# A change to a kernel

A Trainium2 kernel in raw Bass. Each change is traced through the code before it is run; then its result is given, and at the end why.

## The inputs

From the reference program:

~~~python
D_MODEL = 2048
BATCH = 1
SEQ = 512
DEPTH = 1
GRID_W = 64
ROPE_THETA = 10000.0
Q_BLOCK = 128
RMS_EPS = 1e-6
MLA_HEADS = 8
MLA_Q_RANK = 512
MLA_KV_RANK = 256
MLA_NOPE_DIM = 128
MLA_ROPE_DIM = 64
MLA_V_DIM = 128
GQA_HEADS = 8
GQA_KV_HEADS = 2
GQA_HEAD_DIM = 128
GQA_GROUP = GQA_HEADS // GQA_KV_HEADS
N_EXPERTS = 16
EC_CAPACITY = 2
EXPERT_FF = 1024
IN_WIDTHS = (
    MLA_Q_RANK,
    MLA_KV_RANK,
    MLA_ROPE_DIM,
    GQA_HEADS * GQA_HEAD_DIM,
    GQA_KV_HEADS * GQA_HEAD_DIM,
    GQA_KV_HEADS * GQA_HEAD_DIM,
    D_MODEL,
    D_MODEL,
)
IN_COLS = sum(IN_WIDTHS)
IN_SPLITS = tuple(int(s) for s in np.cumsum(IN_WIDTHS)[:-1])
kernel_name = "hybrid_mla_gqa_axial_ec_moe_encoder"
_drawn_inputs = setup_inputs
def setup_inputs(seed: int = 0) -> dict:
    key = jax.random.key(seed)
    ks = jax.random.split(key, 24)
    f32 = jnp.float32
    L = DEPTH
    def w(k, shape, fan_in):
        return jax.random.normal(k, shape, f32) * (fan_in ** -0.5)
    def gain(k, shape):
        return 1.0 + 0.02 * jax.random.normal(k, shape, f32)
    return {
        "x": jax.random.normal(ks[0], (BATCH, SEQ, D_MODEL), f32),
        "c": jax.random.normal(ks[1], (BATCH, D_MODEL), f32),
        "w_ada": w(ks[2], (L, D_MODEL, 6 * D_MODEL), D_MODEL),
        "b_ada": 0.02 * jax.random.normal(ks[3], (L, 6 * D_MODEL), f32),
        "g_mix": gain(ks[4], (L, D_MODEL)),
        "w_in": w(ks[5], (L, D_MODEL, IN_COLS), D_MODEL),
        "g_cq": gain(ks[6], (L, MLA_Q_RANK)),
        "g_ckv": gain(ks[7], (L, MLA_KV_RANK)),
        "w_uq": w(ks[8], (L, MLA_Q_RANK, MLA_HEADS * (MLA_NOPE_DIM + MLA_ROPE_DIM)), MLA_Q_RANK),
        "w_ukv": w(ks[9], (L, MLA_KV_RANK, MLA_HEADS * (MLA_NOPE_DIM + MLA_V_DIM)), MLA_KV_RANK),
        "g_qn": gain(ks[10], (L, GQA_HEAD_DIM)),
        "g_kn": gain(ks[11], (L, GQA_HEAD_DIM)),
        "w_br_a": w(ks[12], (L, MLA_HEADS * MLA_V_DIM, D_MODEL), MLA_HEADS * MLA_V_DIM),
        "w_br_b": w(ks[13], (L, GQA_HEADS * GQA_HEAD_DIM, D_MODEL), GQA_HEADS * GQA_HEAD_DIM),
        "w_out": w(ks[14], (L, D_MODEL, D_MODEL), D_MODEL),
        "g_ffn": gain(ks[15], (L, D_MODEL)),
        "w_router": w(ks[16], (L, D_MODEL, N_EXPERTS), D_MODEL),
        "w_e_gate": w(ks[17], (L, N_EXPERTS, D_MODEL, EXPERT_FF), D_MODEL),
        "w_e_up": w(ks[18], (L, N_EXPERTS, D_MODEL, EXPERT_FF), D_MODEL),
        "w_e_down": w(ks[19], (L, N_EXPERTS, EXPERT_FF, D_MODEL), EXPERT_FF),
        "g_final": gain(ks[20], (D_MODEL,)),
    }
def setup_inputs(seed=0):
    import zlib
    import numpy as np
    out = dict(_drawn_inputs(seed))
    spreads = {}
    factors = {'g_mix': 6.085,
     'g_cq': 8.0,
     'g_ckv': 8.0,
     'g_qn': 8.0,
     'g_kn': 7.905,
     'g_ffn': 2.917,
     'g_final': 2.875}
    for name, (base, spread) in spreads.items():
        noise = np.random.default_rng([zlib.crc32(name.encode()), seed]).standard_normal(out[name].shape)
        drawn = base * np.exp(spread * noise) if base else spread * noise
        out[name] = __import__('jax').numpy.asarray(drawn.astype(out[name].dtype))
    for name, factor in factors.items():
        out[name] = (out[name] * factor).astype(out[name].dtype)
    return out
~~~

## The kernel

This version passes the check below. Parts that the changes do not touch are left out, as marked.

~~~python
import math
from contextlib import ExitStack
import numpy as np
import concourse.bass as bass
from concourse import mybir
P = 128
D = 2048
S = 512
T = S // P
KD = D // P
QR, KVR, ROPE, DH = 512, 256, 64, 128
HM, HG, KVG = 8, 8, 2
# ... lines 13 to 16 left out
W = 512
# ... lines 18 to 35 left out
G_BR = G_GATE + 32
G_OUT = G_BR + 32
G_EXP = G_OUT + 16
PAIRS = NE // 2
ROWS = 2
KG = KD // ROWS
# ... lines 42 to 47 stand in the diff
    half = ROPE // 2
    freqs = (np.float32(10000.0) ** (-np.arange(half, dtype=np.float32) / np.float32(half))).astype(np.float32)
    def tables(pos):
        a = pos.astype(np.float32)[:, None] * freqs[None, :]
        return np.cos(a).astype(np.float32), np.sin(a).astype(np.float32)
    t = np.arange(S)
    c1, s1 = tables(t)
    cr, sr = tables(t // 64)
    cc, sc = tables(t % 64)
    k = np.zeros((P, C_END), np.float32)
    k[:, C_ID:C_ID + P] = np.eye(P)
    k[:, C_FOLD:C_FOLD + 64] = np.concatenate([np.eye(64), np.eye(64)])
    k[:, C_IOTA:C_IOTA + 64] = np.arange(1, 65)[None, :]
    k[:, C_TRI:C_END] = np.triu(np.ones((P, P)))
# ... lines 62 to 69 left out
def encoder_block(nc, x, c, w_ada, b_ada, g_mix, w_in, g_cq, g_ckv, w_uq, w_ukv, g_qn, g_kn,
                  w_br_a, w_br_b, w_out, g_ffn, w_router, w_e_gate, w_e_up, w_e_down, g_final,
                  consts, sig_gates, out):
# ... lines 73 to 84 left out
    w_router_v = w_router[0].rearrange("(k p j) n -> p k j n", p=P, j=ROWS)
    w_gate_v = w_e_gate[0].rearrange("e (k p j) n -> k p e (j n)", p=P, j=ROWS)
    w_up_v = w_e_up[0].rearrange("e (k p j) n -> k p e (j n)", p=P, j=ROWS)
    w_down_v = w_e_down[0].rearrange("e (k p j) n -> k p e (j n)", p=P, j=DJ)
    w_down_last_v = w_e_down[0].rearrange("e (k p j) n -> k e p j n", p=P, j=2 * ROWS)
    sig_v = sig_gates.rearrange("(m p) s -> p m s", p=P)
# ... lines 91 to 97 stand in the diff
        base = {}
        for name, size in sizes.items():
            base[name] = start
            start += size
        base["AB"], sizes["AB"] = base["A"], sizes["A"] + sizes["B"]
        def at(region, offset, name, shape, dt=F32):
            size = 4 * math.prod(shape[1:])
            assert offset + size <= sizes[region], (name, offset, size)
            return nc.alloc_sbuf_tensor_at(name, shape, dt, offset=base[region] + offset)
        stage = at("ring", 0, "stage", [P, NSTAGE, 2, W])
        w_hi = at("ring", 32 * KB, "w_hi", [P, NSPLIT, 2, W], F32R)
        w_lo = at("ring", 40 * KB, "w_lo", [P, NSPLIT, 2, W], F32R)
        ada_tile = at("ada", 0, "ada_tile", [P, NADA, ADA_W])
        ada_acc = at("ada", 16 * KB, "ada_acc", [P, ADA_W])
        sil32 = at("ada", 16 * KB, "sil32", [P, KD, 32])
        zeros = at("ada", 18 * KB, "zeros", [P, W])
        sh_tile = at("B", 13 * KB, "sh_tile", [P, 4, ADA_W])
        sh_tiles = [sh_tile[:, i, :] for i in range(4)] + [ada_tile[:, i, :] for i in range(NADA)]
        sh_acc = [at("B", (29 + 4 * i) * KB, f"sh_acc{i}", [P, ADA_W]) for i in range(2)]
        sc_rows = at("B", 0, "sc_rows", [P, W])
        wq = at("ada", 0, "wq", [P, 2, 4, 256])
        wkv = at("ada", 8 * KB, "wkv", [P, 2, 2, 256])
        q_stage = at("ada", 0, "q_stage", [P, T, DH])
        k_stage = at("ada", 2 * KB, "k_stage", [P, T, DH])
        cqT = at("ada", 12 * KB, "cqT", [P, 4, S])
        gt_row = at("ada", 0, "gt_row", [P, D])
        sel = at("ada", 8 * KB, "sel", [P, T, 2, CAP])
        selT = at("ada", 10 * KB, "selT", [P, S], F32R)
        h2T = at("ada", 12 * KB, "h2T", [P, 2, S])
        w_rt = at("ada", 16 * KB, "w_rt", [P, KD, NE])
        tri = at("ada", 10 * KB, "tri", [P, P])
        over = at("ada", 10 * KB + 512, "over", [P, T, 2, NE])
        limits = at("ada", 11 * KB, "limits", [NE, 2, P])
        w_rta = at("ada", 18 * KB, "w_rta", [P, KD, NE])
        shiftT = at("ada", 17 * KB, "shiftT", [NE, P])
        shift_row = at("ada", 17 * KB + 512, "shift_row", [P, NE])
# ... lines 134 to 145 left out
        diag1 = [at("A", (16 + 2 * i) * KB, f"diag1_{i}", [P, 4, P]) for i in range(4)]
        affT = at("A", 0, "affT", [64, S // 2])
        work = at("A", KB, "work", [64, 2, S // 2])
        top = at("A", 3 * KB, "top", [64, CAP])
        top_rev = at("A", 3 * KB + 256, "top_rev", [32, CAP])
        top_all = at("A", 3 * KB + 512, "top_all", [32, CAP])
        top_le = at("A", 3 * KB + 768, "top_le", [32, CAP])
        keep = at("A", 4 * KB, "keep", [P, T, NE])
# ... lines 154 to 162 stand in the diff
        mT = at("B", 0, "mT", [P, KD, S])
        x1 = at("B", 5 * KB, "x1", [P, T, D])
        probs1 = at("B", 0, "probs1", [P, T, S])
        xT = at("C", 0, "xT", [P, KD, S])
        junk = at("A", 32 * KB, "junk", [P, D])
        cor_tile = [at("C", 6656 * i, f"cor_tile{i}", [P, 4, HALF]) for i in range(NCOR)]
        cor_rows = at("C", 20 * KB, "cor_rows", [P, 2, HALF])
        zjunk = at("C", 24 * KB, "zjunk", [P, W])
        sh32 = at("C", 30 * KB, "sh32", [P, KD, 32])
        sig = at("C", 0, "sig", [P, 4, S])
        rope_kc = at("C", 8 * KB, "rope_kc", [P, T, 32])
        rope_ks = at("C", 8 * KB + 512, "rope_ks", [P, T, 32])
        rope_gc = at("C", 9 * KB, "rope_gc", [P, T, 2, 32])
        rope_gs = at("C", 10 * KB, "rope_gs", [P, T, 2, 32])
        g_qk = [at("C", 11 * KB + 512 * i, f"g_qk{i}", [P, 2, 2, 32]) for i in range(2)]
        rope_q = [at("C", (12 + i) * KB, f"rope_q{i}", [P, T, 2, 32]) for i in range(4)]
        rope_k = [at("C", (16 + i) * KB, f"rope_k{i}", [P, T, 2, 32]) for i in range(4)]
        r_q = [at("C", (20 + 2 * i) * KB, f"r_q{i}", [P, HG, 2, 32]) for i in range(4)]
        r_k = [at("C", (20 + i) * KB, f"r_k{i}", [P, T, 2, 32]) for i in range(4)]
        r_kr = [at("C", 24 * KB + 512 * i, f"r_kr{i}", [P, T, 32]) for i in range(4)]
        kr2 = at("C", 30 * KB, "kr2", [P, T, P])
        probs0 = at("C", 0, "probs0", [P, T, S])
        pT = at("C", 8 * KB, "pT", [P, 2, S])
        qn = at("C", 12 * KB, "qn", [P, S])
        qr = at("C", 14 * KB, "qr", [P, S])
        kn = at("C", 16 * KB, "kn", [P, S])
        v_sb = at("C", 18 * KB, "v_sb", [P, 2, T, DH])
        krT = at("C", 22 * KB, "krT", [P, S])
        ckvT = at("C", 24 * KB, "ckvT", [P, 2, S])
        sg_in = at("C", 0, "sg_in", [P, 2, 4, S])
        m_tmp = at("C", 16 * KB, "m_tmp", [P, S])
        diag0 = at("C", 18 * KB, "diag0", [P, 4, P])
        junk3 = at("C", 20 * KB, "junk3", [P, W])
        xn = at("C", 0, "xn", [P, T, D])
        gf_row = at("C", 0, "gf_row", [P, D])
        probs = [probs0, probs1]
        small_at = [0]
        def small(name, shape, dt=F32):
            o = small_at[0]
            small_at[0] += (4 * math.prod(shape[1:]) + 31) // 32 * 32
            return at("small", o, name, shape, dt)
        ident = small("ident", [P, P])
        iota = small("iota", [P, 64])
        qtab = small("qtab", [P, S])
        ones = small("ones", [P, P])
        modcol = small("modcol", [P, 96])
        bcol = small("bcol", [P, 96])
        pcol = small("pcol", [P, 54])
        siluc = small("siluc", [P, 16])
        a1 = small("a1", [P, KD])
        ssq = small("ssq", [P, 16])
        rstd = small("rstd", [P, 16])
        unused = small("unused", [P, 1])
        ssq2 = small("ssq2", [P, T, 4])
        zssq = small("zssq", [P, 16, T])
        zr = small("zr", [P, 16, T])
        eps_c = small("eps_c", [P, 1])
        nmax = small("nmax", [P, 2, 8])
        rsum = small("rsum", [P, 2, 8])
        aff = small("aff", [P, T, 2 * NE])
        zcol = small("zcol", [P, T * NE])
        slots = small("slots", [P, T, NE + 2])
        lmx = small("lmx", [P, 8])
        val = small("val", [P, 1])
        limit = small("limit", [32, 2])
        prow = at("B", 32 * KB, "prow", [54, P])
        brow = at("B", 32 * KB + 512, "brow", [96, P])
        ffn_rows = at("B", 33 * KB, "ffn_rows", [3 * KG, P, ROWS])
        bank = [ctx.enter_context(nc.psum_tensor(f"bank{i}", [P, W], F32)) for i in range(8)]
        def sem(name):
            return ctx.enter_context(nc.semaphore(name))
# ... lines 234 to 240 stand in the diff
        ada_done, ada_col_done, ada_col_ready = sem("ada_done"), sem("ada_col_done"), sem("ada_col_ready")
        act_seq, dve_seq = sem("act_seq"), sem("dve_seq")
        a1_ready = sem("a1_ready")
        std_ready, rstd_ready, xn_ready = sem("std_ready"), sem("rstd_ready"), sem("xn_ready")
        xT_done, xT_act, xT_dve = sem("xT_done"), sem("xT_act"), sem("xT_dve")
        h32_ready, hT_hi_ready, hT_lo_ready = sem("h32_ready"), sem("hT_hi_ready"), sem("hT_lo_ready")
# ... lines 247 to 263 left out
        diag_ready, row_done, row_ready = sem("diag_ready"), sem("row_done"), sem("row_ready")
        mT_ready, m_hi, m_lo, x1_in, x1_ready = sem("mT_ready"), sem("m_hi"), sem("m_lo"), sem("x1_in"), sem("x1_ready")
        sq2_seq, shift_done, shift_ready, wrta_ready, h2T_act = (
            sem("sq2_seq"), sem("shift_done"), sem("shift_ready"), sem("wrta_ready"), sem("h2T_act"))
        choice_ready, choice_done = sem("choice_ready"), sem("choice_done")
        wr_in, std2_ready, rstd2_ready, xn2_ready = sem("wr_in"), sem("std2_ready"), sem("rstd2_ready"), sem("xn2_ready")
# ... lines 270 to 275 stand in the diff
            sem("gather_done"), sem("xg_ready"), sem("sgm_ready"), sem("silu_ready"), sem("he_ready"))
# ... lines 277 to 283 stand in the diff
                return m % 4, sh_full[m % 4], 16 * (m // 4) + 16
            turn, i = (m - KD) // 8, (m - KD) % 8
            if i < 4:
                return i, sh_full[i], 16 * (KD // 4 + turn) + 16
            return i, ada_full[i - 4], 16 * (SC_USES - 2 + turn) + 16
        block = ctx.enter_context(nc.Block())
# ... lines 290 to 295 left out
        def _(sp):
            def load_chunk(n, c, src):
                sp.wait_ge(lo_ready, n + 1)
                width = src.shape[2]
                sp.dma_start(stage[:, c % NSTAGE, :, 0:width], src).then_inc(stage_full[c % NSTAGE], 16)
            def load_ada(m, k, r):
                sp.wait_ge(ada_done, m + 1)
                sp.dma_start(ada_tile[:, k % NADA, :], w_ada_v[:, k, ds(r * ADA_W, ADA_W)]).then_inc(ada_full[k % NADA], 16)
            for row, n, src in ((32, 16, c[0]), (0, 16, g_mix[0]), (16, 16, g_ffn[0]), (48, 4, g_cq[0]), (52, 2, g_ckv[0])):
                sp.dma_start(prow[row:row + n, :], src.rearrange("(k p) -> k p", p=P)).then_inc(rows_in, 16)
# ... lines 306 to 312 stand in the diff
                sp.dma_start(dst[:, :], consts[:, a:b]).then_inc(consts_in, 16)
            sc_count, sh_count = [0], [0]
            def load_scale(n):
                for _ in range(n):
                    m = sc_count[0]
                    sc_count[0] += 1
# ... lines 319 to 323 left out
            def load_shift(n):
                for _ in range(n):
# ... lines 326 to 331 left out
                    elif m >= KD + 4:
                        sp.wait_ge(sc_used, 32)
                    elif m >= 4:
# ... lines 335 to 392 left out
            def load_tables():
                sp.wait_ge(cor_added, 8)
                for dst, a, b in ((rope_kc, C_KC, C_KS), (rope_ks, C_KS, C_GC)):
                    sp.dma_start(dst[:, :, :], consts[:, a:b].rearrange("p (t f) -> p t f", t=T)).then_inc(tab_in, 16)
                for dst, a, b in ((rope_gc, C_GC, C_GS), (rope_gs, C_GS, C_GS + 256)):
                    sp.dma_start(dst[:, :, :, :], consts[:, a:b].rearrange("p (t h f) -> p t h f", t=T, h=2)).then_inc(tab_in, 16)
                for dst, g in zip(g_qk, (g_qn, g_kn)):
                    sp.dma_start(dst[:, :, :, :].rearrange("p r x d -> p (r x d)"), g[0].partition_broadcast(P)).then_inc(tab_in, 16)
# ... lines 401 to 448 left out
            sp.dma_start(w_rt[:, :, :].rearrange("p (k j) n -> p k j n", j=ROWS), w_router_v).then_inc(wr_in, 16)
            sp.dma_start(tri[:, :], consts[:, C_TRI:C_END]).then_inc(wr_in, 16)
            for t in range(T):
                sp.wait_ge(m_lo, min(KD, 4 * t + 7))
                sp.dma_start(x1[:, t, :], x_v[:, t, :]).then_inc(x1_in, 16)
            with sp.Fori(1, 4) as j:
                for c8 in range(8):
# ... lines 456 to 462 stand in the diff
                elif stage_of == 2 and last_pair:
                    jd, u = 2 + (g - KG // 2) // 2, g % 2
                    dst = slot[:, :, :].rearrange("p j (i n) -> p (j i) n", n=W)
                    src = w_down_last_v[u, 2 * p + e, :, :, jd * W:(jd + 1) * W]
# ... lines 467 to 483 stand in the diff
                    sp.wait_ge(e_used, EC * p + cc - NSLOT + 1)
                    load_expert_chunk(p, cc, False)
            for cc in range(EC):
# ... lines 487 to 493 stand in the diff
                    sp.dma_start(out_v[:, t, half * 2 * W:(half + 1) * 2 * W], res[t][:, half * 2 * W:(half + 1) * 2 * W])\
                        .then_inc(stored, 16)
            sp.wait_ge(stored, 16 * 2 * T)
        @block.tensor
# ... lines 498 to 505 stand in the diff
                last = nc.tensor.transpose(bank[5][:, 160 + 3 * KG * j:160 + 3 * KG * (j + 1)], ffn_rows[:, :, j], ident[0:3 * KG, 0:3 * KG])
            last.then_inc(cols_done, 1)
            def ada_columns(i, done, count, ada_acc=ada_acc, by_rows=False):
                ada_rows = ada_acc[:, :].rearrange("q (k p j) -> q k p j", p=P, j=ROWS)
                pe.wait_ge(done, count)
                pe.wait_ge(ada_col_ready, i + 1)
                for i in range(8):
                    piece = ada_rows[:, i // ROWS, :, i % ROWS] if by_rows else ada_acc[:, i * P:(i + 1) * P]
                    last = mm(bank[7][:, i:i + 1], piece, ones[:, 0:1], start=True, stop=True)
# ... lines 515 to 519 left out
            def dense_block(n0, g0, chunks, k0, act_hi, act_lo, weights_stationary, ready=None, ready_from=0, before=None, free_from=None):
                for cc in range(chunks):
# ... lines 522 to 527 left out
                    for b in range(4):
# ... lines 529 to 531 left out
                        for i, (a, w) in enumerate(passes):
                            if b == 0 and i == 2:
                                pe.wait_ge(lo_ready, n0 + cc + 1 + NSTAGE)
                            for kk in range(2):
# ... lines 536 to 538 left out
                                if weights_stationary:
                                    last = mm(bank[b][:, :], w[:, s, kk, b * P:(b + 1) * P], a[:, k, :], start=first, stop=end)
                                else:
                                    last = mm(bank[b][:, :], a[:, k, b * P:(b + 1) * P], w[:, s, kk, :], start=first, stop=end)
                        if b == 3:
                            last.then_inc(chunk_used, 1)
                        elif cc == chunks - 1:
                            last.then_inc(acc_done, 1)
            for t in range(T):
                pe.wait_ge(xn_ready, t + 1)
                for i in range(4):
                    if t:
                        pe.wait_ge((xT_act, xT_dve)[i // 2], 2 * (t - 1) + i % 2 + 1)
                    for kk in range(4):
                        k = 4 * i + kk
                        last = nc.tensor.transpose(bank[i][:, kk * P:(kk + 1) * P], x_sb[:, t, k * P:(k + 1) * P], ident[:, :])
                    last.then_inc(xT_done, 1)
            pe.wait_ge(consts_in, 16 * 2)
            def scale_unit(q, u):
# ... lines 558 to 560 left out
                for j in range(4):
# ... lines 562 to 564 left out
                    last = mm(bank[7][32 * j:32 * j + 32, :], sil32[:, 4 * u + j, :], tile, start=u == 0, stop=u == 3)
                last.then_inc(sc_used, 2)
            def scale_columns(q):
                pe.wait_ge(sc_rows_ready, q + 1)
                for i in range(4):
                    last = mm(bank[7][:, i:i + 1], sc_rows[:, i * P:(i + 1) * P], ones[:, 0:1], start=True, stop=True)
                last.then_inc(sc_col_done, 1)
            def latent_chunk(n, between):
# ... lines 573 to 576 left out
                for b in range(4):
# ... lines 578 to 581 left out
                    elif b < 3:
# ... lines 583 to 585 left out
                    for i, (a, w) in enumerate([(hT_hi, w_hi), (hT_lo, w_hi), (hT_hi, w_lo)]):
                        if b == 0 and i == 2:
                            pe.wait_ge(lo_ready, N_Z + n + 1 + NSTAGE)
                        for kk in range(2):
                            first = cc == 0 and i == 0 and kk == 0 and not (second and b != 2)
                            end = cc == 7 and i == 2 and kk == 1 and not (second and b < 2)
                            for acc, w0, w1 in parts:
                                last = mm(acc, a[:, 2 * cc + kk, b * P:(b + 1) * P], w[:, s, kk, w0:w1], start=first, stop=end)
                    if b == 3:
                        last.then_inc(chunk_used, 1)
                    elif cc == 7:
                        last.then_inc(acc_done, 1)
            for b in (4, 5):
                mm(bank[b][:, :], ident[:, :], zeros[:, :], start=True, stop=False)
# ... lines 600 to 616 left out
            def correction(cc):
# ... lines 618 to 622 left out
                for j in range(4):
                    last = mm(bank[4 + half][32 * j:32 * j + 32, 0:HALF], sh32[:, 4 * u + j, :], cor_tile[cc % NCOR][:, j, :],
                              start=u == 0, stop=u == 3)
                last.then_inc(cor_used, 1)
            def correction_rows(cc):
                if cc == 0:
                    pe.wait_ge(cor_rows_ready, 2)
                    for half, b in ((0, 6), (1, 4)):
                        mm(bank[b][:, 0:HALF], ones[:, :], cor_rows[:, half, :], start=True, stop=True).then_inc(cor_done, 1)
# ... lines 632 to 644 left out
            for i in range(7):
                if i >= 4:
                    pe.wait_ge(pro_ready, i - 3)
                for t in range(T):
                    src = kr2[:, t, :] if i == 6 else zc[:, t, i * P:(i + 1) * P]
                    last = nc.tensor.transpose(bank[4 + i % 4][:, t * P:(t + 1) * P], src, ident[:, :])
                last.then_inc(pro_done, 1)
            def project_mla(H, b, use):
                pe.wait_ge(hw_full[b], 64 * use)
                pe.wait_ge(v_ready, H + 1)
                for k in range(4):
                    last = mm(bank[5][:, :], wq[:, b, k, P:2 * P], cqT[:, k, :], start=k == 0, stop=k == 3)
                last.then_inc(qr_done, 1)
                pe.wait_ge(o_lo, H + 1)
                for k in range(4):
                    last = mm(bank[4][:, :], wq[:, b, k, 0:P], cqT[:, k, :], start=k == 0, stop=k == 3)
                last.then_inc(qn_done, 1)
                pe.wait_ge(qr_ready, H + 1)
                for t in range(T):
                    for k in range(2):
                        last = mm(bank[5][:, t * P:(t + 1) * P], ckvT[:, k, t * P:(t + 1) * P], wkv[:, b, k, P:2 * P],
# ... lines 666 to 668 left out
                for k in range(2):
                    last = mm(bank[4][:, :], wkv[:, b, k, 0:P], ckvT[:, k, :], start=k == 0, stop=k == 1)
                last.then_inc(kn_done, 1)
            def scores_mla(H):
                for qb in range(4):
                    pe.wait_ge(exp_done, 4 * H + qb + 1)
                    mm(bank[qb][:, :], qr[:, qb * P:(qb + 1) * P], krT[:, :], start=True, stop=False)
                    if qb == 0:
                        pe.wait_ge(kn_ready, H + 1)
                    mm(bank[qb][:, :], qn[:, qb * P:(qb + 1) * P], kn[:, :], start=False, stop=True).then_inc(s_done, 1)
            def attend(Hp, b):
                pe.wait_ge(p_ready, Hp + 1)
                def times_v(kt):
# ... lines 682 to 684 left out
                    mm(bank[4][:, :], v_sb[:, b, kt, :], pT[:, kt % 2, :], start=kt == 0, stop=kt == 3).then_inc(pv_done, 1)
                for kt in range(4):
                    pe.wait_ge(pT_ready, 4 * Hp + kt + 1)
                    for qb in range(4):
                        last = nc.tensor.transpose(bank[6 + kt % 2][:, qb * P:(qb + 1) * P],
                                                   probs[b][:, qb, kt * P:(kt + 1) * P], ident[:, :])
# ... lines 691 to 704 left out
            def transpose_q(H):
                pe.wait_ge(qs_ready, H - HM + 1)
                for t in range(T):
                    last = nc.tensor.transpose(bank[5][:, t * P:(t + 1) * P], q_stage[:, t, :], ident[:, :])
# ... lines 709 to 714 left out
            with pe.Fori(0, 2) as n:
                for g in range(4):
                    H = 4 * n + g + HM
                    if g == 0:
                        pe.wait_ge(ks_ready, n + 1)
                        pe.wait_ge(o_lo, H + 1)
                        for t in range(T):
                            last = nc.tensor.transpose(bank[4][:, t * P:(t + 1) * P], k_stage[:, t, :], ident[:, :])
# ... lines 723 to 725 left out
                    for qb in range(4):
                        pe.wait_ge(exp_done, 4 * H + qb + 1)
                        mm(bank[qb][:, :], qn[:, qb * P:(qb + 1) * P], kn[:, :], start=True, stop=True).then_inc(s_done, 1)
# ... lines 729 to 733 left out
            def gate_row(q, diag):
                pe.wait_ge(diag_ready, q + 1)
                mm(bank[5][:, :], ones[:, :], diag[:, :, :], start=True, stop=True).then_inc(row_done, 1)
# ... lines 737 to 741 left out
            def transpose_x1(jb, i):
# ... lines 743 to 747 left out
                elif k == 15:
                    pe.wait_ge(h2T_ready, 13)
                elif k >= 2:
                    pe.wait_ge(h2T_ready, k - 1)
                for t in range(T):
                    x1_rows = x1[:, t, :].rearrange("q (k p j) -> q k p j", p=P, j=ROWS)
                    last = nc.tensor.transpose(bank[4 + i % 2][:, t * P:(t + 1) * P], x1_rows[:, k // ROWS, :, k % ROWS], ident[:, :])
                last.then_inc(h2T_done, 1)
            def logits(jb, i):
                k = 4 * jb + i
                if k == 0:
                    pe.wait_ge(wrta_ready, 1)
                    mm(bank[6][:, 0:T * NE], ident[:, :], zcol[:, :], start=True, stop=False)
                if jb < 3:
                    pe.wait_ge(h2T_ready, k + 1)
                elif i % 2 == 0:
# ... lines 764 to 766 left out
                for t in range(T):
                    last = mm(bank[6][:, t * NE:(t + 1) * NE], h2T[:, i % 2, t * P:(t + 1) * P], w_rta[:, k, :],
# ... lines 769 to 779 left out
            pe.wait_ge(wr_in, 32)
            for k in range(KD):
                last = mm(bank[7][0:NE, 0:1], w_rt[:, k, :], modcol[:, 48 + k:49 + k], start=k == 0, stop=k == KD - 1)
# ... lines 783 to 785 left out
            mm(bank[7][:, 64:64 + NE], shiftT[:, :], ident[0:NE, 0:NE], start=True, stop=True).then_inc(shift_done, 1)
            for j in (2, 3):
                dense_block(N_OUT + 8 * j, G_OUT + 4 * j, 8, 0, mT_hi, mT_lo, False, before=route_beside(j - 1))
            for i in range(6):
                if i < 4:
                    transpose_x1(3, i)
                if i >= 2:
                    logits(3, i - 2)
            def keep_warm(n):
                for _ in range(n):
                    mm(bank[6][:, :], ones[:, :], diag1[0][:, :, :], start=True, stop=True)
            pe.wait_ge(aff_ready, 1)
            for i in range(2):
                last = nc.tensor.transpose(bank[4][0:64, i * P:(i + 1) * P], aff[:, 2 * i:2 * i + 2, :], ident[:, :])
            last.then_inc(affT_done, 1)
            pe.wait_ge(acc_free, G_EXP + 4)
            for q in range(4):
                pe.wait_ge(diag_ready, 5 + q)
                mm(bank[q][:, :], ones[:, :], diag1[q][:, :, :], start=True, stop=True).then_inc(row_done, 1)
            pe.wait_ge(choice_ready, 1)
            keep_warm(2)
            for i in range(2):
                pe.wait_ge(choice_ready, i + 2)
                nc.tensor.transpose(bank[5 + 2 * i][:, 0:NE], limits[:, i, :], ident[0:NE, 0:NE]).then_inc(choice_done, 1)
            pe.wait_ge(choice_ready, 5)
            mm(bank[4][:, 0:P], tri[:, :], over[:, :, :, :], start=True, stop=False)
            for n in range(1, T):
                last = mm(bank[4][:, 2 * NE * n:P], ones[:, :], over[:, 0:T - n, :, :], start=False, stop=n == T - 1)
            last.then_inc(choice_done, 1)
            keep_warm(2)
            def gather(b, u):
                for i in range(4):
                    for t in range(T):
                        last = mm(bank[b][:, i * P:(i + 1) * P], xn[:, t, (4 * u + i) * P:(4 * u + i + 1) * P],
                                  sel[:, t, :, :], start=t == 0, stop=t == T - 1)
                last.then_inc(gather_done, 1)
            def gather_two(g):
                if g >= 4:
                    pe.wait_ge(xg_ready, g - 3)
                for i in range(ROWS):
                    for t in range(T):
                        last = mm(bank[4 + g % 4][:, i * P:(i + 1) * P], xn[:, t, (ROWS * g + i) * P:(ROWS * g + i + 1) * P],
                                  sel[:, t, :, :], start=t == 0, stop=t == T - 1)
                last.then_inc(gather_done, 1)
            def scatter(p, jd):
                pe.wait_ge(ylo_ready, 4 * p + jd + 1)
                for t in range(T):
                    if jd > 0:
                        pe.wait_ge(scat_added, 16 * p + 4 * (jd - 1) + t + 1)
                    mm(bank[4 + t][:, :], selT[:, t * P:(t + 1) * P], y_hi[jd % 2][:, :], start=True, stop=False)
                    mm(bank[4 + t][:, :], selT[:, t * P:(t + 1) * P], y_lo[jd][:, :], start=False, stop=True)\
# ... lines 837 to 843 stand in the diff
                    k = ROWS * g + j
# ... lines 845 to 851 stand in the diff
                for j in range(DJ):
                    k = DJ * g + j
# ... lines 854 to 860 stand in the diff
                for j in range(ROWS):
                    k = ROWS * m + j
# ... lines 863 to 869 stand in the diff
                for i in range(2 * ROWS):
# ... lines 871 to 877 stand in the diff
                    k_end = ROWS * (g + 1)
                    if first:
                        if g == 0:
                            pe.wait_ge(row_ready, 8)
                        pe.wait_ge(xg_ready, g + 1)
                    elif g == 0:
# ... lines 884 to 890 left out
                for g in range(KG):
# ... lines 892 to 894 left out
                    if ROWS * (g + 1) == 4:
# ... lines 896 to 899 left out
                        for t in range(T):
                            last = nc.tensor.transpose(bank[4][:, t * P:(t + 1) * P], sel[:, t, :, :], ident[:, :])
                        last.then_inc(selT_done, 1)
                        for t in range(T):
                            last = mm(bank[5][:, 0:2], sel[:, t, :, :], aff[:, t, ds(2 * p, 2)], start=t == 0, stop=t == T - 1)
# ... lines 905 to 910 left out
                for h in range(2):
                    pe.wait_ge(he_ready, 2 * p + h + 1)
                    dj = 2 * ROWS if last_pair else DJ
                    he_rows = sg[:, h, :].rearrange("q (k p j) -> q k p j", p=P, j=dj)
                    for f in range(4):
                        last = nc.tensor.transpose(bank[6 + h][:, f * P:(f + 1) * P], he_rows[:, f // dj, :, f % dj], ident[:, :])
# ... lines 917 to 944 left out
            for t in range(T):
                pe.wait_ge(scat_added, 16 * (PAIRS - 1) + 8 + t + 1)
                mm(bank[4 + t][:, :], selT[:, t * P:(t + 1) * P].bitcast(F32), y32[3][:, :], start=True, stop=True).then_inc(scat_done, 1)
        @block.scalar
        def _(act):
# ... lines 950 to 954 left out
            def load_table(function):
                A(unused[:, :], ones[:, 0:1], function)
# ... lines 957 to 1142 left out
            def square_out(j, t):
                act.wait_ge(x1_ready, 4 * j + t + 1)
                if not isinstance(j, int) or j + t > 0:
                    act.wait_ge(sq2_seq, 4 * j + t)
                A(junk3[:, :], x1[:, t, ds(W * j, W)], ACT.Square, accum_out=ssq2[:, t, ds(j, 1)]).then_inc(sq2_seq, 1)
# ... lines 1148 to 1165 left out
            def normalised(t):
                A(xn[:, t, :].rearrange("q (k j p) -> q k j p", j=ROWS, p=P), x1[:, t, :].rearrange("q (k p j) -> q k j p", p=P, j=ROWS),
# ... lines 1168 to 1175 left out
            for q in range(4):
                act.wait_ge(row_done, 5 + q)
                A(gt_row[:, q * W:(q + 1) * W], bank[q][:, :], ACT.Copy).then_inc(row_ready, 1)
            def first_tokens(g):
                act.wait_ge(gather_done, g + 1)
                for i in range(ROWS):
                    k = ROWS * g + i
# ... lines 1183 to 1197 left out
            def final_square(jd, t):
                act.wait_ge(scat_added, 16 * (PAIRS - 1) + 4 * jd + t + 1)
                act.wait_ge(sq2_seq, 16 + 4 * jd + t)
                A(junk3[:, :], x1[:, t, jd * W:(jd + 1) * W], ACT.Square, accum_out=ssq2[:, t, jd:jd + 1]).then_inc(sq2_seq, 1)
# ... lines 1202 to 1204 left out
            def final_std(t):
                act.wait_ge(std3_ready, t + 1)
                A(ssq[:, 12 + t:13 + t], ssq[:, 8 + t:9 + t], ACT.Sqrt, bias=eps_c[:, :], scale=1.0 / D).then_inc(rstd3_ready, 1)
            def act_pair(p, first, last_pair):
# ... lines 1209 to 1214 left out
                act.wait_ge(e_used, EC * p + 2 * KG)
# ... lines 1216 to 1246 left out
        def _(dve):
# ... lines 1248 to 1266 left out
            V.memset(ones[:, :], 1.0)
# ... lines 1268 to 1276 left out
            ffn_cols = bank[5][:, 160:160 + 3 * KD].rearrange("p (j s k) -> p s k j", j=ROWS, s=3)
            V.tensor_copy(pcol[:, 16:32].rearrange("p (k j) -> p k j", j=ROWS), ffn_cols[:, 0, :, :]).then_inc(cols_ready, 1)
            V.tensor_copy(bcol[:, 48:80].rearrange("p (s k j) -> p s k j", s=2, j=ROWS), ffn_cols[:, 1:3, :, :]).then_inc(cols_ready, 1)
# ... lines 1280 to 1403 left out
            def rotated(x1_, x2_, tables, tmp):
                for dst, x, table in zip(tmp, (x1_, x2_, x1_, x2_), tables):
                    last = V.tensor_tensor(dst, x, table, ALU.mult)
# ... lines 1407 to 1409 left out
            def rope_tables():
                dve.wait_ge(tab_in, 16 * 6)
                for g, tables in zip(g_qk, (rope_q, rope_k)):
                    for dst, trig, x in zip(tables, (rope_gc, rope_gs, rope_gs, rope_gc), (0, 1, 0, 1)):
                        last = V.tensor_tensor(dst[:, :, :, :], trig[:, :, :, :], g[:, :, x, :].unsqueeze(1).broadcast_to([P, T, 2, 32]), ALU.mult)
# ... lines 1415 to 1419 left out
            def rope_latent():
                kr1, kr_2 = zc[:, :, 768:800], zc[:, :, 800:832]
                tables = (rope_kc, rope_ks, rope_ks, rope_kc)
                for dst, x, table in zip(r_kr, (kr1, kr_2, kr1, kr_2), tables):
                    last = V.tensor_tensor(dst[:, :, :], x, table[:, :, :], ALU.mult)
# ... lines 1425 to 1435 left out
            def rope_part(cc):
                if cc == 0:
                    rope_tables()
                elif cc < 5:
                    rope_queries(cc - 1)
                elif cc == 5:
                    rope_latent()
                    keys_normalised()
                elif cc == 6:
# ... lines 1445 to 1447 left out
            def gate_block(j, r):
                for cc in range(8):
# ... lines 1450 to 1452 left out
                    if isinstance(j, int) and j == 0 and cc == 6:
# ... lines 1454 to 1469 left out
            for i in range(7):
                dve.wait_ge(pro_done, i + 1)
                src = bank[4 + i % 4][:, :]
                if i < 4:
                    ins = V.tensor_scalar(cqT[:, i, :], src, pcol[:, 48 + i:49 + i], None, ALU.mult)
                elif i < 6:
                    dve.wait_ge(pro_done, 7)
                    ins = V.tensor_scalar(ckvT[:, i - 4, :], src, pcol[:, 48 + i:49 + i], None, ALU.mult)
                else:
                    ins = V.tensor_copy(krT[:, :], src)
# ... lines 1480 to 1525 left out
            def gate_diag(col, dst):
                V.tensor_tensor(dst[:, :, :], ident[:, :].unsqueeze(1).broadcast_to([P, 4, P]),
                                modcol[:, ds(col, 4)].unsqueeze(2).broadcast_to([P, 4, P]), ALU.mult).then_inc(diag_ready, 1)
            def gate_row(q, j):
                dve.wait_ge(row_done, q + 1)
# ... lines 1531 to 1572 left out
            def add_out(j, n_next):
                for b in range(4):
# ... lines 1575 to 1577 left out
                    V.tensor_tensor(x1[:, b, ds(W * j, W)], x1[:, b, ds(W * j, W)], m_tmp[:, :], ALU.add).then_inc(x1_ready, 1)
# ... lines 1579 to 1595 left out
            dve.wait_ge(wr_in, 32)
# ... lines 1597 to 1599 left out
            V.tensor_scalar(shiftT[:, :], ones[0:NE, :], bank[7][0:NE, 0:1], None, ALU.mult).then_inc(shift_ready, 1)
# ... lines 1601 to 1629 left out
            src = affT[:, :]
            for i in range(CAP // 8):
                link(V.max(top[:, 8 * i:8 * i + 8], src))
                if i < CAP // 8 - 1:
                    link(V.match_replace(work[:, i % 2, :], top[:, 8 * i:8 * i + 8], src, -1.0))
                    src = work[:, i % 2, :]
# ... lines 1636 to 1640 left out
            V.tensor_scalar(limits[:, 0, :], ones[0:NE, :], limit[0:NE, 0:1], None, ALU.mult).then_inc(choice_ready, 1)
            link(V.tensor_scalar(top_le[:, :], top_all[:, :], limit[:, 0:1], 0.0, ALU.is_le, ALU.add, accum_out=limit[:, 1:2]))
            V.tensor_scalar(limits[:, 1, :], ones[0:NE, :], limit[0:NE, 1:2], None, ALU.mult).then_inc(choice_ready, 1)
# ... lines 1644 to 1665 left out
            def y_scaled(p, jd, chunks):
                dve.wait_ge(e_used, EC * p + chunks)
# ... lines 1668 to 1673 left out
            def add_scattered_tile(p, jd, t):
                dve.wait_ge(scat_done, 16 * p + 4 * jd + t + 1)
                V.tensor_tensor(x1[:, t, jd * W:(jd + 1) * W], x1[:, t, jd * W:(jd + 1) * W], bank[4 + t][:, :],
# ... lines 1677 to 1680 left out
            def y_added(p):
                for jd in range(4):
                    y_scaled(p, jd, EC)
# ... lines 1684 to 1691 left out
            def dve_pair(p, first, last_pair):
# ... lines 1693 to 1702 left out
                for j in range(2):
                    dve.wait_ge(e_used, EC * p + 4 * KG)
# ... lines 1705 to 1707 left out
                if last_pair:
# ... lines 1709 to 1717 left out
                    y_scaled(p, 3, EC)
# ... lines 1719 to 1723 left out
            def square_sum(t):
                dve.wait_ge(sq2_seq, 16 + 12 + t + 1)
                V.tensor_reduce(ssq[:, 8 + t:9 + t], ssq2[:, t, :], AX.X, ALU.add).then_inc(std3_ready, 1)
            def results(t):
                dve.wait_ge(rstd3_ready, t + 1)
                link(V.reciprocal(rstd[:, t:t + 1], ssq[:, 12 + t:13 + t]))
                for half in range(2):
                    cols = slice(half * 2 * W, (half + 1) * 2 * W)
                    V.scalar_tensor_tensor(res[t][:, cols], x1[:, t, cols], rstd[:, t:t + 1], gf_row[:, cols], ALU.mult, ALU.mult)\
                        .then_inc(res_ready, 1)
            add_scattered_tile(PAIRS - 1, 3, 0)
            add_scattered_tile(PAIRS - 1, 3, 1)
            square_sum(0)
# ... lines 1737 to 1743 stand in the diff
                    square_sum(t + 1)
                results(t)
        @block.gpsimd
        def _(pool):
            G = nc.gpsimd
            pool.wait_ge(zpost_ready, 2)
# ... lines 1750 to 1765 left out
            for q in range(4):
                G.tensor_tensor(diag1[q][:, :, :], ident[:, :].unsqueeze(1).broadcast_to([P, 4, P]),
                                modcol[:, 80 + 4 * q:84 + 4 * q].unsqueeze(2).broadcast_to([P, 4, P]), ALU.mult)\
                    .then_inc(diag_ready, 1)
_INS = ["x", "c", "w_ada", "b_ada", "g_mix", "w_in", "g_cq", "g_ckv", "w_uq", "w_ukv", "g_qn", "g_kn",
        "w_br_a", "w_br_b", "w_out", "g_ffn", "w_router", "w_e_gate", "w_e_up", "w_e_down", "g_final"]
def kernel(**inputs):
    import numpy as _np
# ... lines 1774 to 1780 stand in the diff
        arrays[f"in_{name}"] = a
        args.append(nc.dram_tensor(f"in_{name}", a.shape, _mybir.dt.from_np(a.dtype), kind="ExternalInput").ap())
    k = shape_constants()
    arrays["in_consts"] = k
    args.append(nc.dram_tensor("in_consts", k.shape, _mybir.dt.float32, kind="ExternalInput").ap())
    args.append(nc.dram_tensor("sig_gates", (2 * D, S), _mybir.dt.float32, kind="Internal").ap())
# ... lines 1787 to 1790 left out
~~~

## The check

Each version is built for the chip and then run in the instruction-level simulator with its race detector on. The run must end, and the outputs must be finite and agree with the reference within bounds. A version can fail by a data race, a semaphore race, a deadlock, NaN or inf, wrong values, a read of memory that it has not written, or a refusal by the build. The simulator fills memory that was never written with NaN and refuses most reads of bytes that still belong to an earlier tile.

## Change 1, to the kernel above

~~~diff
--- before.py
+++ after.py
@@ -42,6 +42,7 @@
 DJ = ROWS // 2
 EC, NSLOT = 6 * KG, 24 // ROWS
 USES = EC // NSLOT
+NFIRST = 4
 C_ID, C_FOLD, C_IOTA, C_QTAB = 0, 128, 192, 256
 C_KC, C_KS, C_GC, C_GS, C_TRI, C_END = 768, 896, 1024, 1280, 1536, 1664
 def shape_constants():
@@ -91,7 +92,7 @@
     ctx = ExitStack()
     with ctx:
         KB = 1024
-        sizes = {"ring": 48 * KB, "ada": 20 * KB, "A": 64 * KB, "B": 37 * KB, "C": 32 * KB, "small": 6 * KB + 512}
+        sizes = {"ring": 48 * KB, "ada": 20 * KB, "A": 79 * KB, "B": 37 * KB, "C": 32 * KB, "small": 6 * KB + 512}
         arena_at = (nc.sbuf_base + 31) // 32 * 32
         ctx.enter_context(nc.sbuf_tensor("arena", [P, sum(sizes.values()) // 4], F32))
         start = arena_at
@@ -154,9 +155,24 @@
         place = at("A", 4 * KB + 256, "place", [P, T, NE])
         room = at("A", 4 * KB + 512, "room", [P, NE])
         e_slot = [at("ring", 8 * i * KB, f"e_slot{i}", [P, ROWS, 2 * W]) for i in range(6)]
-        e_slot += [at("AB", (29 + 8 * i) * KB, f"e_slot{6 + i}", [P, ROWS, 2 * W]) for i in range(5)]
+        e_slot += [at("AB", (44 + 8 * i) * KB, f"e_slot{6 + i}", [P, ROWS, 2 * W]) for i in range(5)]
         e_slot += [at("ada", 12 * KB, "e_slot11", [P, ROWS, 2 * W])]
+        e_slot += [at("A", o * KB, f"e_first{i}", [P, ROWS, 2 * W]) for i, o in enumerate((28, 36, 12, 20))]
         res = [at("A", 8 * i * KB, f"res{i}", [P, D]) for i in (0, 1, 6, 7)]
+        def expert_slot(p, c):
+            if not (isinstance(p, int) and p == 0):
+                return (c + 8) % NSLOT
+            if c < NSLOT + NFIRST:
+                return c
+            return (c - NSLOT - NFIRST) % NSLOT
+        def expert_full(p, c):
+            if not (isinstance(p, int) and p == 0):
+                return e_full[expert_slot(p, c)], 16 * USES * p + 16 * ((c + 8) // NSLOT)
+            if c < NSLOT:
+                return e_full[c], 16
+            if c < NSLOT + NFIRST:
+                return first_full[(c - NSLOT) // 2], 32
+            return e_full[expert_slot(p, c)], 16 * ((c - NSLOT - NFIRST) // NSLOT) + 32
         x_sb = at("B", 0, "x_sb", [P, T, D])
         zc = at("B", 0, "zc", [P, T, LAT])
         zg = at("B", 13 * KB, "zg", [P, T, GQ])
@@ -234,7 +250,7 @@
         stage_full = [sem(f"stage_full{i}") for i in range(NSTAGE)]
         hi_ready, lo_ready, chunk_used = sem("hi_ready"), sem("lo_ready"), sem("chunk_used")
         acc_done, acc_free = sem("acc_done"), sem("acc_free")
-        consts_in, ident_in, rows_in = sem("consts_in"), sem("ident_in"), sem("rows_in")
+        consts_in, rows_in = sem("consts_in"), sem("rows_in")
         x_in = [sem(f"x_in{t}") for t in range(T)]
         cols_done, cols_ready, sigc_ready, siluc_ready = sem("cols_done"), sem("cols_ready"), sem("sigc_ready"), sem("siluc_ready")
         ada_full = [sem(f"ada_full{i}") for i in range(NADA)]
@@ -270,6 +286,7 @@
         h2T_done, h2T_ready, logit_done = sem("h2T_done"), sem("h2T_ready"), sem("logit_done")
         lsub_ready, lexp_ready, aff_ready, affT_done = sem("lsub_ready"), sem("lexp_ready"), sem("aff_ready"), sem("affT_done")
         e_full = [sem(f"e_full{i}") for i in range(NSLOT)]
+        first_full = [sem(f"first_full{i}") for i in range(NFIRST // 2)]
         e_used = sem("e_used")
         sel_ready, selT_done, selT_ready, val_done, val_ready = sem("sel_ready"), sem("selT_done"), sem("selT_ready"), sem("val_done"), sem("val_ready")
         gather_done, xg_ready, sgm_ready, silu_ready, he_ready = (
@@ -277,7 +294,7 @@
         tr_done, heT_ready = sem("tr_done"), sem("heT_ready")
         y32_ready, yhi_ready, ylo_ready = sem("y32_ready"), sem("yhi_ready"), sem("ylo_ready")
         scat_done, scat_added = sem("scat_done"), sem("scat_added")
-        gf_in, std3_ready, rstd3_ready, res_ready = sem("gf_in"), sem("std3_ready"), sem("rstd3_ready"), sem("res_ready")
+        std3_ready, rstd3_ready, res_ready = sem("std3_ready"), sem("rstd3_ready"), sem("res_ready")
         stored = sem("stored")
         def shift_slot(m):
             if m < KD:
@@ -306,7 +323,7 @@
             sp.dma_start(brow[:, :], b_ada[0].rearrange("(k p) -> k p", p=P)).then_inc(rows_in, 16)
             sp.dma_start(ffn_rows[0:KG, :, :], g_ffn[0].rearrange("(k p j) -> k p j", p=P, j=ROWS)).then_inc(rows_in, 16)
             sp.dma_start(ffn_rows[KG:3 * KG, :, :], b_ada[0, 3 * D:5 * D].rearrange("(k p j) -> k p j", p=P, j=ROWS)).then_inc(rows_in, 16)
-            sp.dma_start(ident[:, :], consts[:, C_ID:C_FOLD]).then_inc(ident_in, 16)
+            sp.dma_start(ident[:, :], consts[:, C_ID:C_FOLD]).then_inc(rows_in, 16)
             for t in range(T):
                 sp.dma_start(x_sb[:, t, :], x_v[:, t, :]).then_inc(x_in[t], 16)
             for dst, a, b in ((iota, C_IOTA, C_QTAB), (qtab, C_QTAB, C_KC)):
@@ -456,7 +473,7 @@
                     load_chunk(N_OUT + 8 * j + c8, c8, w_out_v[:, 2 * c8:2 * c8 + 2, ds(W * j, W)])
             def load_expert_chunk(p, c, last_pair):
                 stage_of, g, e = c // (2 * KG), c % (2 * KG) // 2, c % 2
-                slot = e_slot[c % NSLOT]
+                slot = e_slot[expert_slot(p, c)]
                 if stage_of == 2 and last_pair and g < KG // 2:
                     rows = slice(g % 2 * ROWS, (g % 2 + 1) * ROWS)
                     dst, src = slot[:, :, :], w_down_last_v[g // 2, 2 * p + e, :, rows, 0:2 * W]
@@ -467,17 +484,19 @@
                 else:
                     src = (w_gate_v, w_up_v, w_down_v)[stage_of][g][:, ds(2 * p + e, 1), :]
                     dst = slot[:, :, :].rearrange("p j n -> p (j n)").unsqueeze(1)
-                sp.dma_start(dst, src).then_inc(e_full[c % NSLOT], 16)
-            for cc in range(NSLOT):
+                sp.dma_start(dst, src).then_inc(expert_full(p, c)[0], 16)
+            for cc in range(NSLOT + NFIRST):
                 if cc < 4:
                     sp.wait_ge(lo_ready, N_EXP + 2 * cc + 2)
                 elif cc == 4:
                     sp.wait_ge(chunk_used, N_EXP + NSPLIT)
                 elif cc == 11:
                     sp.wait_ge(lsub_ready, 1)
+                elif cc == 14:
+                    sp.wait_ge(row_done, 8)
                 load_expert_chunk(0, cc, False)
-            for cc in range(NSLOT, EC):
-                sp.wait_ge(e_used, cc - NSLOT + 1)
+            for cc in range(NSLOT + NFIRST, EC):
+                sp.wait_ge(e_used, cc - NSLOT + 1 - (NFIRST if cc < 2 * NSLOT + NFIRST else 0))
                 load_expert_chunk(0, cc, False)
             with sp.Fori(1, PAIRS - 1) as p:
                 for cc in range(EC):
@@ -487,7 +506,7 @@
                 sp.wait_ge(e_used, EC * (PAIRS - 1) + cc - NSLOT + 1)
                 load_expert_chunk(PAIRS - 1, cc, True)
             sp.wait_ge(xg_ready, KG + 4 * (PAIRS - 1))
-            sp.dma_start(gf_row[:, :], g_final.partition_broadcast(P)).then_inc(gf_in, 16)
+            sp.dma_start(gf_row[:, :], g_final.partition_broadcast(P)).then_inc(wr_in, 16)
             for t in range(T):
                 for half in range(2):
                     sp.wait_ge(res_ready, 2 * t + half + 1)
@@ -498,8 +517,7 @@
         def _(pe):
             mm = nc.tensor.matmul
             pe.sem_inc(chunk_used, NSPLIT)
-            pe.wait_ge(rows_in, 16 * 8)
-            pe.wait_ge(ident_in, 16)
+            pe.wait_ge(rows_in, 16 * 9)
             nc.tensor.transpose(bank[5][:, 0:54], prow[:, :], ident[0:54, 0:54])
             nc.tensor.transpose(bank[5][:, 64:160], brow[:, :], ident[0:96, 0:96])
             for j in range(ROWS):
@@ -837,7 +855,7 @@
                         .then_inc(scat_done, 1)
             def chunks_full(p, c):
                 for e in range(2):
-                    pe.wait_ge(e_full[(c + e) % NSLOT], 16 * USES * p + 16 * ((c + e) // NSLOT) + 16)
+                    pe.wait_ge(*expert_full(p, c + e))
             def up_chunks(p, c, b0, g):
                 chunks_full(p, c)
                 for j in range(ROWS):
@@ -845,7 +863,7 @@
                     for h in range(2):
                         for e in range(2):
                             last = mm(bank[b0 + h][64 * e:64 * e + 64, :], xgT[:, k, e, :],
-                                      e_slot[(c + e) % NSLOT][:, j, h * W:(h + 1) * W], start=k == 0, stop=k == KD - 1)
+                                      e_slot[expert_slot(p, c + e)][:, j, h * W:(h + 1) * W], start=k == 0, stop=k == KD - 1)
                 last.then_inc(e_used, 2)
             def down_chunks(p, c, g):
                 chunks_full(p, c)
@@ -854,7 +872,7 @@
                     for h in range(4):
                         for e in range(2):
                             last = mm(bank[h][64 * e:64 * e + 64, :], heT[:, k, 64 * e:64 * e + 64],
-                                      e_slot[(c + e) % NSLOT][:, 2 * j + h // 2, h % 2 * W:(h % 2 + 1) * W], start=k == 0, stop=k == 7)
+                                      e_slot[expert_slot(p, c + e)][:, 2 * j + h // 2, h % 2 * W:(h % 2 + 1) * W], start=k == 0, stop=k == 7)
                 last.then_inc(e_used, 2)
             def down_half_chunks(p, c, m):
                 chunks_full(p, c)
@@ -863,7 +881,7 @@
                     for h in range(2):
                         for e in range(2):
                             last = mm(bank[h][64 * e:64 * e + 64, :], heT[:, k, 64 * e:64 * e + 64],
-                                      e_slot[(c + e) % NSLOT][:, j, h * W:(h + 1) * W], start=k == 0, stop=k == 7)
+                                      e_slot[expert_slot(p, c + e)][:, j, h * W:(h + 1) * W], start=k == 0, stop=k == 7)
                 last.then_inc(e_used, 2)
             def down_quarter_chunks(p, c, jd, u):
                 chunks_full(p, c)
@@ -871,7 +889,7 @@
                     k = 2 * ROWS * u + i
                     for e in range(2):
                         last = mm(bank[jd][64 * e:64 * e + 64, :], heT[:, k, 64 * e:64 * e + 64],
-                                  e_slot[(c + e) % NSLOT][:, i // 2, i % 2 * W:(i % 2 + 1) * W], start=k == 0, stop=k == 7)
+                                  e_slot[expert_slot(p, c + e)][:, i // 2, i % 2 * W:(i % 2 + 1) * W], start=k == 0, stop=k == 7)
                 last.then_inc(e_used, 2)
             def pe_pair(p, first, last_pair):
                 for g in range(KG):
@@ -1737,7 +1755,7 @@
             add_scattered_tile(PAIRS - 1, 3, 2)
             square_sum(1)
             add_scattered_tile(PAIRS - 1, 3, 3)
-            dve.wait_ge(gf_in, 16)
+            dve.wait_ge(wr_in, 48)
             results(0)
             for t in range(1, T):
                 if t < T - 1:
@@ -1774,7 +1792,7 @@
     import concourse.bacc as _bacc
     from concourse import mybir as _mybir
     from concourse.bass_utils import run_bass_kernel_spmd as _run
-    nc = _bacc.Bacc("TRN2", target_bir_lowering=False, num_devices=1)
+    nc = _bacc.Bacc("TRN2", target_bir_lowering=False, num_devices=1, dynamic_dma_scratch_size=1024)
     arrays, args = {}, []
     for name in _INS:
         a = _np.ascontiguousarray(inputs[name])
~~~

### Trace

1. Hunks in order.
 - `NFIRST = 4` is new.
 - Region `"A"` grows from 64 to 79 KB.
 - Slots 6 to 10 move from AB 29 KB to AB 44 KB. Four `e_first` slots appear at A 28, 36, 12 and 20 KB. `expert_slot` and `expert_full` are new.
 - `ident_in` goes and `first_full` (two semaphores) arrives. `gf_in` goes.
 - The `ident` load now increments `rows_in`.
 - `load_expert_chunk` uses the new mapping. The first loop runs `NSLOT + NFIRST` trips with a `row_done` wait at 14, and the second has a shifted `e_used` wait.
 - The `gf_row` load increments `wr_in`. PE waits `rows_in` for 16 * 9.
 - `chunks_full` and the four matmul helpers use the mapping. DVE waits `wr_in` for 48.
 - `Bacc` receives `dynamic_dma_scratch_size=1024`.

2. Constants. `ROWS` = 2, `KD` = 16, `KG` = 8, `EC` = 48, `NSLOT` = 12, `USES` = 4. One slot is [P, 2, 1024] F32, 8 KB. The list is 6 + 5 + 1 + 4 = 16 slots, so indices 12 to 15 are A 28-36, 36-44, 12-20 and 20-28 KB.

3. Space. Before: 48+20+64+37+32+6.5 = 207.5 KB = 212480 bytes. After: 222.5 KB = 227840 bytes. The Trainium skill's SBUF page gives 224 KiB active = 229376 bytes less a 16 KiB descriptor scratch. With 16384 the old total is 228864; with 1024 the new total is 228864, the same. That reads the new argument as bytes per partition. Whatever `nc.sbuf_base` adds otherwise is unchanged. Only SP is seen to issue DMAs, and SP's are hardware-generated, so a smaller software ring costs nothing visible. Closed under that reading.

4. Moved slots. AB 44 + 40 = 84 KB, which is 79 + 5, so slot 10 ends at B 5 KB, where `x1` starts. The old end was 29 + 40 = 69 = 64 + 5. Same place in B; closed. `res` at A 0, 8, 48 and 56 KB overlaps slots 6 to 8, but is written after `add_scattered_tile(PAIRS - 1, 3, ...)`, past every expert matmul.

5. Mapping, pair 0. c = 0..11 uses slots 0..11 at 16. c = 12..15 uses slots 12..15: (12, 13) on `first_full[0]`, (14, 15) on `first_full[1]`, each waited at 32, the full total of two DMAs. c = 16: slot 0 at 16 * 0 + 32 = 32, its second load. c = 28: slot 0, 48. c = 47: (47 - 16) % 12 = 7, count 16 * 2 + 32 = 64. So slots 0-7 have four loads and 8-11 have three.

6. Mapping, later pairs. p = 1, c = 0: slot 8, 64 + 16 * (8 // 12) = 64, the fourth load of slot 8. c = 4: slot 0, 64 + 16 = 80, its fifth. c = 47: slot 55 % 12 = 7, 64 + 64 = 128, its eighth. At p = 7, c = 47 the count is 448 + 64 = 512. Producer and consumer both call `expert_full`. Agrees.

7. Reuse waits. c = 16 waits 16 - 12 + 1 - 4 = 1, and PE adds 2 after chunks 0 and 1, so chunk 0 has been read. c = 27 waits 12, chunk 11's. c = 28 waits 17; slot 0's prior user is chunk 16. c = 47 waits 36; the prior user of slot 7 is chunk 35. Pair 1, c = 0 waits 48 + 0 - 11 = 37; the prior user of slot 8 is pair 0's chunk 36. All close.

8. Merged semaphores. `rows_in` receives five `prow` loads, `brow`, two `ffn_rows` and `ident`: nine, 144, and PE waits 16 * 9. `wr_in` receives `w_rt` and `tri` (32, waited by PE and DVE), then `gf_row`. Could `gf_row` fill the early wait of 32? It is issued after `sp.wait_ge(xg_ready, KG + 4 * (PAIRS - 1))`, and those gathers follow PE's own `wr_in` wait. DVE's router work also precedes its expert work. The final 48 is a full total. Closed.

9. The four first slots against earlier tenants of A. `diag1` is `at("A", (16 + 2 * i) * KB, ...)`, [P, 4, P] F32, 2 KB each: 16-18, 18-20, 20-22 and 22-24 KB. Slot 14 (12-20 KB) covers `diag1[0]` and `diag1[1]`; slot 15 (20-28 KB) covers `diag1[2]` and `diag1[3]`. The old layout used nothing of A below 29 KB for slots, so the overlap is new. Who frees `diag1`? The new guard is `elif cc == 14: sp.wait_ge(row_done, 8)`.

10. What does `row_done` 8 prove? ACT's `act.wait_ge(row_done, 5 + q)` for the second group shows that counts 1 to 4 belong to the earlier `gate_row` calls and 5 to 8 to PE's `mm(bank[q][:, :], ones[:, :], diag1[q][:, :, :], ...).then_inc(row_done, 1)`. So 8 means those four matmuls are done. Is there a later reader? `keep_warm` is `mm(bank[6][:, :], ones[:, :], diag1[0][:, :, :], start=True, stop=True)`. It is called right after that loop, following `pe.wait_ge(choice_ready, 1)`, as `keep_warm(2)`. It is called again after the last `choice_done`. So four reads of `diag1[0]`, A 16-18 KB, come after `row_done` reaches 8.

11. Does anything else hold the chunk 14 DMA back until then? SP's waits before it are `lo_ready` (`N_EXP` + 2, 4, 6, 8), `chunk_used` at `N_EXP + NSPLIT`, `lsub_ready` 1 at cc 11 and `row_done` 8. `lsub_ready` comes from the router softmax, ahead of `aff_ready`, which PE awaits before `row_done` 5. None follows `keep_warm`. The matmuls in `keep_warm` increment nothing.

12. Could PE be ordered the other way, through a wait that follows the load? `keep_warm` waits only on `choice_ready` (1, then up to 5 before the second call), which DVE raises in its choice work. DVE's shown choice lines do not wait on an expert chunk, and `first_full[1]` is waited by PE only in `chunks_full`, later. So neither order is established: the SP DMA writes A 12-20 KB while PE reads A 16-18 KB. SP's wait is met at the fourth `diag1` matmul, just when PE stands at `choice_ready`, and an 8 KB-per-partition transfer lasts microseconds, so real overlap is likely too.

13. Does the value matter? `keep_warm` writes `bank[6]`, which `gather_two` restarts with `start=t == 0`, so the result is discarded. Values would survive, yet the two accesses remain unordered and the detector is on.

14. Remaining tenants. Slots 12 and 13 (28-44 KB) cover `junk` at 32-40 KB, and mostly bytes that old slots covered. Slot 15 covers `diag1[2]` and `diag1[3]`, last read by the `row_done` 8 matmuls; closed by that wait. The tiles in lines 134 to 145 are left out, so their place in A cannot be checked. `top`, `keep`, `place` and `room` lie below 5 KB.

15. Weighing. Mapping, counts, reuse and space agree. The one fault is slot 14's first load, guarded by `row_done` 8 although `keep_warm` still reads `diag1[0]` afterwards. It needs no unseen line, and no schedule gives the two an ordering edge. The forecast is a data race in SBUF between an SP DMA write and a PE read.

Verdict before the run: it fails with a data race (chance of passing: 5 in 100).

### Result

The version failed with a data race.

~~~text
RaceCondition: Single-core race (core 0)
WRITE(e_first2_122) without proper synchronization with prior op READ(diag1_0_95) which is PE instruction #5134, but this WRITE is only synchronized with PE instructions through #5132. The current op is SDMA packets on HWDGE queue of SP (qSPDynamicHW) engines 0,1,2,3,4,5,6,7,8,9,10,11,12,13,14,15 (#449 on engine 0).
Prior Instruction I-5935 :  PE Matmult out=[dt.float32@bank6_set:[[512, 128], [1, 512]]] in=[dt.float32@diag1_0_95_set:[[512, 128], [1, 512]], dt.float32@ones_187_set:[[128, 128], [1, 128]]] start_tensor_calc=True stop_tensor_calc=True tile_size=(128, 128) tile_position=(0, 0) 
Current Instruction I-1097 :  SP DMACopy wait:S[row_done]>=8 out=[dt.float32@e_first2_122_set:[[2048, 128], [1, 2048]]] in=[dt.float32@in_w_e_gate_set+1835008:[[2048, 128], [1, 2048]]] queue=qSPDynamicHW mode=Copy oob_is_err=True cce_op=AluOpType.bypass single_packet=False ant_dge_precooked=True  update:S[first_full1]+=16
~~~

## Trying a fix

Steps 10 to 12 found this fault: PE #5134 is a `keep_warm` read of `diag1[0]`, `row_done` 8 covers PE only through #5132, and `e_first2` is slot 14's load. The wait must follow both `keep_warm` calls; `gather_done` 1 does, and keeps all four slots.

~~~diff
--- before.py
+++ after.py
@@ -494,5 +494,5 @@
                     sp.wait_ge(lsub_ready, 1)
                 elif cc == 14:
-                    sp.wait_ge(row_done, 8)
+                    sp.wait_ge(gather_done, 1)
                 load_expert_chunk(0, cc, False)
             for cc in range(NSLOT + NFIRST, EC):
~~~

The first gather's increment comes after the `diag1` matmuls and both `keep_warm` calls in PE's order, so the load of slot 14, and that of 15 behind it, follows every printed read. Chunks 0 to 13 are issued earlier and the first gather needs no expert chunk, so no cycle is visible. Counts and space are unchanged. The left risk is a tile of lines 134 to 145 in A 12 to 28 KB. Chance of passing: 85 in 100.

The patched version passed the check.

The pass confirms that `gather_done` 1 orders the load of slot 14 after the reads that raced; the patched version was not run on a chip. The patch cures the fault but adds more order than needed: chunks 14 and 15 now also wait for the first gather, though no printed tile under slot 15 is read after `row_done` 8. The loads behind them gain no new order, since chunk 16 already waits for `e_used`, which PE raises only after that gather. The other place to mend is the `diag1[0]` operand of `keep_warm`. The tile of lines 134 to 145 that the forecast feared drew no complaint.

## Why change 1 failed

The rule that decides the case is the race message's: a write needs an ordering edge after every earlier read of its bytes. Before the change layout alone kept the expert loads off `diag1`, because the expert slots in A began at 29 KB.

On a chip the race itself should harm nothing (not run): the read cannot alter the DMA's bytes, and the product is discarded, since by the Trainium skill's PSUM page the first matmul of a group overwrites.

The trace in hindsight. The trace named the reported cause. Steps 9 to 11 decided it, and step 13 rightly held the values harmless. Step 15's "It needs no unseen line" says too much, since step 11 leans on left-out lines for the place of `lsub_ready`. Step 4's list of the slots under `res` leaves out slot 14: the tile at A 8 to 16 KB covers part of its 12 to 20 KB. The reason that step 4 gives, that `res` is written past every expert matmul, holds for that slot too. Recounted, step 3 gives 228864 bytes for both layouts, step 7 gives waits of 1, 12, 17, 36 and 37, and step 8 gives 144 and 48.

Step 3's scratch reading and step 12's likely overlap rest on guesses. The patched version's pass shows that the moved slots, the new counts and the scratch size pass the check. The tiles left open in step 14 raise no complaint there, with chunks 14 and 15 loaded later than in the change.

To carry over. When a buffer is placed over older tiles and its first load is guarded by a semaphore count, list every reader of those tiles after the instruction that brings the count, including warm-up matmuls whose results are thrown away and that increment nothing.
